# A change to a kernel

A Trainium2 kernel in Tile. Each change is traced through the code before it is run; then its result is given, and at the end why.

## The inputs

From the reference program:

~~~python
D_MODEL = 1024
BATCH = 1
SEQ = 1024
DEPTH = 1
MLA_HEADS = 8
QK_NOPE = 64
QK_ROPE = 32
V_HEAD = 64
Q_LORA = 256
KV_LORA = 128
ROPE_THETA = 10000.0
Q_BLOCK = 128
MLA_WIDTH = MLA_HEADS * V_HEAD
RWKV_HEADS = 8
RWKV_HEAD = 64
RWKV_WIDTH = RWKV_HEADS * RWKV_HEAD
DECAY_LORA = 64
A_LORA = 64
GATE_LORA = 128
GN_EPS = 64e-5
N_BRANCHES = 2
MIX_WIDTH = MLA_WIDTH + RWKV_WIDTH
FFN_HIDDEN = 2816
CONV_WIDTH = 3
NORM_EPS = 1e-6
MLA_COLS = Q_LORA + KV_LORA + QK_ROPE
RWKV_COLS = 3 * RWKV_WIDTH + A_LORA + 2 * DECAY_LORA + 2 * GATE_LORA
GATE_COLS = N_BRANCHES * D_MODEL
IN_COLS = MLA_COLS + RWKV_COLS + GATE_COLS
GLA_HEADS = 4
GLA_DK = 64
GLA_DV = 128
GLA_QK_WIDTH = GLA_HEADS * GLA_DK
GLA_WIDTH = GLA_HEADS * GLA_DV
GATE_RANK = 16
GATE_NORMALIZER = 16.0
CHUNK = 64
CONV_WIDTH_2 = D_MODEL // 2
CONV_GROUPS = 8
CONV_K = 3
MIX_WIDTH_2 = GLA_WIDTH + CONV_WIDTH_2
D_FF = int(math.ceil(8 * D_MODEL / 3 / 256) * 256)
COL_Q = GLA_QK_WIDTH
COL_K = GLA_QK_WIDTH
def setup_inputs(seed=0):
    out = dict(first_inputs(seed))
    for name, value in second_inputs(seed + 1).items():
        if name != "x":
            out[name + "_2"] = value
    return out
def setup_inputs(seed=0):
    import zlib
    import numpy as np
    out = dict(_drawn_inputs(seed))
    spreads = {}
    factors = {'q_a_norm_g': 8.0,
     'kv_a_norm_g': 8.0,
     'qn_norm_g': 8.0,
     'qr_norm_g': 8.0,
     'kn_norm_g': 8.0,
     'kr_norm_g': 8.0,
     'w2': 57.617,
     'ln_x_b': 14.53,
     'ffn_conv_b': 4.086,
     'b_gate_2': 8.0,
     'gla_norm_g_2': 24.45,
     'norm2_g_2': 5.06,
     'norm_f_g_2': 8.028,
     'a0': 6.959,
     'k_k': 5.621,
     'k_a': 5.123,
     'ln_x_g': 5.934,
     'norm_ffn_g': 2.739}
    for name, (base, spread) in spreads.items():
        noise = np.random.default_rng([zlib.crc32(name.encode()), seed]).standard_normal(out[name].shape)
        drawn = base * np.exp(spread * noise) if base else spread * noise
        out[name] = __import__('jax').numpy.asarray(drawn.astype(out[name].dtype))
    for name, factor in factors.items():
        out[name] = (out[name] * factor).astype(out[name].dtype)
    return out
~~~

## The kernel

This version passes the check below. Parts that the changes do not touch are left out, as marked.

~~~python
import math
from contextlib import ExitStack
import numpy as np
import concourse.bass as bass
import concourse.tile as tile
from concourse import mybir
from concourse.masks import make_identity
F32 = mybir.dt.float32
F32R = mybir.dt.float32r
I32 = mybir.dt.int32
AF = mybir.ActivationFunctionType
ALU = mybir.AluOpType
AX = mybir.AxisListType
P = 128
T = 1024
D = 1024
KD = D // P
NCH = 16
FH = 2816
NF = FH // P
NORM_EPS = 1e-6
GN_EPS = 64e-5
DEC = math.exp(-0.5)
QSCALE = 1.0 / math.sqrt(96.0)
HALF = (slice(0, 512), slice(512, 1024))
def _wt(w):
    k, c = w.shape
    return np.ascontiguousarray(w.reshape(k // P, P, c // P, P).transpose(2, 1, 0, 3).reshape(c // P, P, k))
def _cols(v):
    return v.reshape(-1, P).T
GN0 = 7
MS = (0, 1, 4, 5, 6, 7, 2, 3)
LNEXP = "natural_log_exp_and_others"
TANH = "exp_and_others"
SILU = "silu_and_others"
ORDER = (1, 2, 6, 5, 3, 7, 4)
GROUPS = [(0, 4), (4, 4), (8, 3)]
def _wd(w):
    t = w.reshape(NF // 2, 2, P, KD, P).transpose(3, 2, 1, 0, 4)
    return np.concatenate([np.ascontiguousarray(t[:, :, :, p0:p0 + n]).reshape(-1) for p0, n in GROUPS])
ROT = np.concatenate([np.arange(16, 32), np.arange(0, 16)])
def layout(inp):
    a = {k: np.asarray(v) for k, v in inp.items()}
    o = {}
    o["xT"] = np.ascontiguousarray(a["x"][0].T.reshape(KD, P, T))
    o["pos"] = np.ascontiguousarray(a["positions"].reshape(1, T))
    w = a["w_in"][0]
    rw = w[:, 416:2400]
    lo = rw[:, 1536:]
    rope = w[:, 384:416]
    order = [lo[:, 0:128], lo[:, 128:192], rope, rope[:, ROT], lo[:, 192:320], lo[:, 320:448]]
    for j in range(4):
        for b in range(3):
            order.append(rw[:, b * 512 + j * P: b * 512 + (j + 1) * P])
    gt = w[:, 2400:]
    for j in range(8):
        order += [gt[:, j * P:(j + 1) * P], gt[:, D + j * P: D + (j + 1) * P]]
    order += [w[:, :384]]
    o["w_in"] = _wt(np.concatenate(order, 1))
    def mu(v):
        lo = v[1536:]
        parts = [lo[0:128], lo[128:192], np.zeros(64, v.dtype), lo[192:320], lo[320:448]]
        for j in range(4):
            for b in range(3):
                parts.append(v[b * 512 + j * P: b * 512 + (j + 1) * P])
        return _cols(np.concatenate(parts))
    qr, kr = a["qr_norm_g"][0], a["kr_norm_g"][0]
    vec = {
        "g_mix": _cols(a["norm_mix_g"][0]), "g_ffn": _cols(a["norm_ffn_g"][0]),
        "g1_2": _cols(a["norm1_g_2"][0]), "g2_2": _cols(a["norm2_g_2"][0]),
        "mup": mu(a["shift_mu"][0, 0]), "mun": mu(a["shift_mu"][0, 1]),
        "a0": _cols(a["a0"][0]), "w0f": _cols(a["w0"][0, 0]), "w0b": _cols(a["w0"][0, 1]),
        "k_k": _cols(a["k_k"][0]), "k_a": _cols(a["k_a"][0]), "r_k": _cols(a["r_k"][0].reshape(-1)),
# ... lines 74 to 96 left out
    o["wu"] = _wt(a["w_ffn_up"][0])
    o["wd"] = _wd(a["w_ffn_down"][0])
    o["w_in_2"] = _wt(np.concatenate([a["w_in_2"][0][:, :1536], a["w_in_2"][0][:, 1552:]], 1))
    o["w_a_2"] = np.ascontiguousarray(a["w_in_2"][0][:, 1536:1552].reshape(8, P, 16).transpose(1, 0, 2).reshape(P, 128))
# ... lines 101 to 103 left out
    o["wu_2"] = _wt(a["w_ffn_up_2"][0])
    o["wd_2"] = _wd(a["w_ffn_down_2"][0])
    o["gfin"] = _cols(a["norm_f_g_2"]).copy()
    inv = np.float32(10000.0) ** (-np.arange(0, 32, 2, dtype=np.float32) / np.float32(32))
    sg = np.where(np.arange(32) < 16, -1.0, 1.0)
    one = np.ones(32)
    o["cst"] = np.ascontiguousarray(np.stack([
        np.tile(inv, 8), np.concatenate([one, one, one, sg]), np.concatenate([one, one, sg, sg])], 1).astype(np.float32))
    return o
VEC = [("g_mix", 8), ("g_ffn", 8), ("g1_2", 8), ("g2_2", 8), ("mup", 16), ("mun", 16), ("a0", 4), ("w0f", 4), ("w0b", 4),
# ... lines 114 to 116 left out
class Prog:
    def __init__(self, nc, tc, I, O):
        self.nc, self.tc, self.I, self.O = nc, tc, I, O
        self.n, self.aset, self.filler, self.tab = 0, None, [], []
    def nm(self, s):
        self.n += 1
        return f"{s}_{self.n}"
    def acts(self, name):
        if self.aset != name:
            self.aset, old = name, self.tab
            self.pre, self.tab = self.nc.scalar.preload_act_table_set(name).ins, []
            for q in old:
                self.after(self.pre, q)
    def after(self, ins, prev):
        self.tc.add_manual_dep(ins, prev.name, mybir.DependencyInfo(mybir.DependencyClass.NoSync, mybir.DependencyReason.DATA), reason="tables")
    def act(self, tables, *a, **k):
        self.acts(tables)
        ins = self.nc.scalar.activation(*a, **k).ins
        self.after(ins, self.pre)
        self.tab.append(ins)
    def t(self, pool, shape, tag, dt=F32, **kw):
        return pool.tile(shape, dt, tag=tag, name=self.nm(tag), **kw)
    def v(self, name, i=0):
        o = self.voff[name] + i
        return self.vec[:, o:o + 1]
    def split(self, hi, lo, src, lo_eng=None):
        nc = self.nc
        nc.scalar.copy(hi, src)
        (lo_eng or nc.gpsimd).tensor_tensor(out=lo, in0=src, in1=hi, op=ALU.subtract)
    def wload(self, ap, n, lo_eng=None):
        raw = self.t(self.wraw, [P, 1024], "wraw")
        hi = self.t(self.wsp, [P, 1024], "whi", F32R)
        lo = self.t(self.wsp, [P, 1024], "wlo", F32R)
        self.nc.sync.dma_start(out=raw[:, :n], in_=ap)
        self.split(hi[:, :n], lo[:, :n], raw[:, :n], lo_eng)
        return hi, lo
    def mm3(self, ps, w, x, k, nk, m=P, halves=(0, 1), wcol=None):
        nc = self.nc
        whi, wlo = w
        xhi, xlo = x
        c = k * m if wcol is None else wcol
        for n, (a, b) in enumerate(((whi, xhi), (whi, xlo), (wlo, xhi))):
            for h in halves:
                nc.tensor.matmul(ps[:m, h * 512:(h + 1) * 512], a[:, c:c + m], b[:, h * 512:(h + 1) * 512],
                                 start=(k == 0 and n == 0), stop=(k == nk - 1 and n == 2))
    def dense(self, ap, xs, w=None):
        w = w or self.wload(ap, len(xs) * P)
        ps = self.t(self.psA, [P, T], "mm")
        for k in range(len(xs)):
            self.mm3(ps, w, xs[k], k, len(xs))
        return ps
    def rstd(self, out, ss, scale, tmp, eps=None):
        nc = self.nc
        self.act(LNEXP, tmp, ss, AF.Ln, bias=(self.eps if eps is None else eps)[:ss.shape[0], :], scale=scale)
        self.act(LNEXP, out, tmp, AF.Exp, scale=-0.5)
    def consts(self, pool):
# ... lines 173 to 203 left out
        V = lambda n, c: self.vec[:, self.voff[n]:self.voff[n] + c]
# ... lines 205 to 219 left out
    def prologue(self):
        nc = self.nc
        self.rb = self.t(self.hp, [P, T], "rb")
        xs = []
        for k in range(KD):
# ... lines 225 to 229 left out
            nc.scalar.activation(hi, x, AF.Copy, scale=g)
            nc.vector.scalar_tensor_tensor(out=lo, in0=x, scalar=g, in1=hi, op0=ALU.mult, op1=ALU.subtract)
            xs.append((hi, lo))
            if k == 1:
# ... lines 234 to 244 left out
        for h in range(2):
            ss = self.t(self.psB, [P, 512], "s1")
            nc.tensor.matmul(ss, self.ones, acc[:, HALF[h]], start=True, stop=True)
            self.act(LNEXP, tmp[:, HALF[h]], ss, AF.Ln, bias=self.eps, scale=1.0 / D)
        self.act(LNEXP, self.rb, tmp, AF.Exp, scale=-0.5)
        return xs
    def shifted(self, ps, i, pool, tag):
        nc = self.nc
        u = self.t(self.sc, [P, 1040], "sc")[:, :T]
        nc.vector.tensor_tensor(out=u, in0=ps, in1=self.rb, op=ALU.mult)
        o = self.t(pool, [P, 1040] if tag == "sc" else [P, T], tag)[:, :T]
        nc.scalar.activation(o, u, AF.Copy, scale=self.c0[:, i:i + 1])
        nc.vector.scalar_tensor_tensor(out=o[:, 1:], in0=u[:, :T - 1], scalar=self.v("mup", i), in1=o[:, 1:], op0=ALU.mult, op1=ALU.add)
        nc.vector.scalar_tensor_tensor(out=o[:, :T - 1], in0=u[:, 1:], scalar=self.v("mun", i), in1=o[:, :T - 1], op0=ALU.mult, op1=ALU.add)
        return o
    def scr(self):
        return self.t(self.sc, [P, 1040], "sc")
    def mmf(self, ps, lhsT, rhs):
        for h in range(2):
            self.nc.tensor.matmul(ps[:, h * 512:(h + 1) * 512], lhsT, rhs[:, h * 512:(h + 1) * 512], start=True, stop=True)
    def lora(self, i, xs):
        nc = self.nc
        ps = self.dense(self.I["w_in"][i], xs, self.w0 if i == 0 else None)
# ... lines 268 to 282 left out
    def rwkv_proj(self, j, xs):
        return {b: self.shifted(self.dense(self.I["w_in"][4 + 3 * j + b], xs), 4 + 3 * j + b, self.r1u, f"u{b}") for b in (1, 0, 2)}
    def rwkv_prep(self, j, u):
        nc, I, W = self.nc, self.I, self.wlo
# ... lines 287 to 300 left out
        ps = self.t(self.psA, [P, T], "mm")
        self.mmf(ps, W[0:64, 0, js], self.la[0:64])
        at = self.scr()[:, :T]
        self.act(TANH, at, ps, AF.Tanh, bias=self.half["a0"][:, j:j + 1], scale=0.5)
        sq = self.scr()[:, :T]
        nc.scalar.activation(sq, k, AF.Square, scale=self.v("k_k", j))
        ps = self.t(self.psA, [P, T], "mm")
# ... lines 308 to 322 left out
        ps = self.t(self.psA, [P, T], "mm")
# ... lines 324 to 328 left out
        ps = self.t(self.psA, [P, T], "mm")
# ... lines 330 to 432 left out
        ps = [self.t(psum, [P, 512], f"mmf{h}") for h in range(2)]
# ... lines 434 to 446 left out
    def fill(self, n):
        for _ in range(n):
            if self.filler:
                self.filler.pop(0)()
# ... lines 451 to 470 left out
    def mla_prep(self, xs, pool):
        nc, I = self.nc, self.I
# ... lines 473 to 490 left out
        nc.vector.memset(n32, 1.0 / 32)
        def down(i):
            ps = self.dense(I["w_in"][32 + i], xs)
            u = s_()
            nc.vector.tensor_tensor(out=u, in0=ps, in1=self.rb, op=ALU.mult)
            return u
        def ssq(u, lhsT, n, sq=None):
            ps = [self.t(self.psB, [P, 512], "s1") for _ in range(2)]
            for i, x in enumerate(u):
                q = s_() if sq is None else sq
                nc.scalar.activation(q[:n], x[:n], AF.Square)
                for h in range(2):
                    nc.tensor.matmul(ps[h], lhsT, q[:n, h * 512:(h + 1) * 512], start=(i == 0), stop=(i == len(u) - 1))
            return ps
        def norm(out, ps, scale, tmp):
            for h in range(2):
                c = slice(h * 512, (h + 1) * 512)
                self.act(LNEXP, tmp[:, c], ps[h], AF.Ln, bias=self.eps, scale=scale)
            self.act(LNEXP, out, tmp, AF.Exp, scale=-0.5)
        raw = s_()
# ... lines 511 to 517 left out
        rb = s_()
# ... lines 519 to 521 left out
        rb = s_()
# ... lines 523 to 526 left out
        rb = s_()
# ... lines 528 to 542 left out
        def keys(h):
            ps = self.t(self.psA, [P, T], "mm")
            self.mm3(ps, wkv, ckv, 0, 1, wcol=h * 64)
            rb = s_()
            p2 = ssq([ps], self.bones, P, rb)
            yield
            norm(rb, p2, 1.0 / 64, rb)
            nc.vector.scalar_tensor_tensor(out=rb, in0=ps, scalar=self.v("kng"), in1=rb, op0=ALU.mult, op1=ALU.mult)
            nc.sync.dma_start(out=self.d_k[h:h + 2], in_=rb)
# ... lines 552 to 576 left out
    def attention(self, pool, p2):
        nc = self.nc
        def turn(places, shape):
            places.append(places.pop(0))
            return self.t(places[-1][0], shape, places[-1][1])
        first = [self.t(pool, [P, 8, 256], "pt0", F32R, bufs=2)]
        raw = lambda: self.t(pool, [P, T], "raw", bufs=2)
# ... lines 584 to 590 left out
        def scores(h, i):
            st, pr = self.t(p2, [P, 6], "st", bufs=4), self.t(p2, [P, T], "pr")
            if i == 0:
# ... lines 594 to 598 left out
                Q = [self.t(p2, [P, T], f"q{n}", F32R) for n in range(2)]
# ... lines 600 to 607 left out
            Q, K, _ = heads[h]
# ... lines 609 to 662 left out
    def rwkv_scan(self, jj, pool, p2):
# ... lines 664 to 711 left out
        def scaled(d, n, c):
            sw = self.t(pool, [P, 2, P], f"sw{d}")
            nc.gpsimd.tensor_tensor(out=sw, in0=st[d][n], in1=self.wc[:, js, d, c].unsqueeze(2).broadcast_to([P, 2, P]), op=ALU.mult)
            return sw
        blk, nxt = [None, None], [block(0, 0), block(1, 7)]
        for step in range(NCH):
            for d in range(2):
# ... lines 719 to 725 left out
                U = self.t(self.psC, [P, 512], f"c{d}")
# ... lines 727 to 736 left out
                O = U
# ... lines 738 to 763 left out
            yield
    def rwkv_out(self, j, each):
        nc = self.nc
        ys = []
        bo = self.big("bo")
        nc.sync.dma_start(out=bo, in_=self.d_bon[j])
        for d in range(2):
# ... lines 771 to 777 left out
            for h, c in enumerate(HALF):
# ... lines 779 to 782 left out
                nc.vector.scalar_tensor_tensor(out=yy[:, c], in0=ps, scalar=self.v("ln_g", j), in1=bo[:, c], op0=ALU.mult, op1=ALU.add)
            for h, c in enumerate(HALF):
                b = b or self.gbank()
                ps = b.pop(0)
# ... lines 787 to 789 left out
        nc.gpsimd.tensor_tensor(out=ys[0], in0=ys[0], in1=ys[1], op=ALU.add)
        each(j, ys[0])
        yield
    SLOTS = {"r": 3, "w": 4, "l": 4, "t": 8, "k": 2, "x": 28}
    def u(self, tag, dt=F32):
        return self.t(self.U[tag], [P, T], tag, dt)
    def bank(self, tag="b"):
        return self.t(self.PB, [P, 512], tag)
    def wparts(self, ap, n):
        raw, hi, lo = self.u("r"), self.u("w", F32R), self.u("w", F32R)
        self.nc.sync.dma_start(out=raw[:, :n], in_=ap)
        self.split(hi[:, :n], lo[:, :n], raw[:, :n], self.nc.vector)
        return hi, lo
    def dense2(self, aps, xs, order=None, ws=None):
        nk = len(xs)
        order = order or (range(nk),)
        ws = ws or [self.wparts(ap, nk * P) for ap in aps]
        ps = [[self.bank("d"), self.bank("d")] for _ in ws]
        for ks in order:
            for (whi, wlo), p in zip(ws, ps):
                for k in ks:
                    xhi, xlo = xs[k]
                    c = slice(k * P, (k + 1) * P)
                    for n, (a, b) in enumerate(((whi, xhi), (whi, xlo), (wlo, xhi))):
                        for h in range(2):
                            self.nc.tensor.matmul(p[h], a[:, c], b[:, HALF[h]], start=(k == order[0][0] and n == 0),
                                                  stop=(k == order[-1][-1] and n == 2))
        return ps
    def both(self, lhsT, rhs):
        ps = [self.bank(), self.bank()]
        for h in range(2):
            self.nc.tensor.matmul(ps[h], lhsT, rhs[:, HALF[h]], start=True, stop=True)
        return ps
    def flip(self, src):
        ps = [self.bank(), self.bank()]
        for i in range(8):
            self.nc.tensor.transpose(ps[i // 4][:, (i % 4) * P:(i % 4 + 1) * P], src[:, i * P:(i + 1) * P], self.ident)
        return ps
    def rsqrt(self, out, ps, scale):
        nc = self.nc
        for h in range(2):
            self.act(LNEXP, out[:, HALF[h]], ps[h], AF.Ln, bias=self.eps, scale=scale)
        self.act(LNEXP, out, out, AF.Exp, scale=-0.5)
    def sigma(self, tag, i):
        g = self.u(tag)
        self.nc.sync.dma_start(out=g, in_=self.d_gate[i])
        self.act(TANH, g, g, AF.Tanh, bias=self.bgh[:, i:i + 1], scale=0.5)
        return g
    def operand(self, src, tag, f=None):
        if f is None:
            f = self.u("l")
            self.nc.sync.dma_start(out=f, in_=src)
        x = self.u(tag, F32R), self.u(tag, F32R)
        self.split(*x, f, self.nc.vector)
        return x
    def early(self):
        ws = [self.wparts(self.I["w_oa"][0], 512)]
        xs = [self.operand(self.d_oa[k], "t") for k in range(3)]
        ws.append(self.wparts(self.I["w_oa"][1], 512))
        xs.append(self.operand(None, "t", self.last))
        return xs, ws
    def mix(self, other, early):
        nc, I = self.nc, self.I
        self.wlg = self.u("k").rearrange("p (d c) -> p d c", d=2)
        ms = []
        for b, wn in enumerate(("w_oa", "w_ob")):
            if b == 0:
                xs = early[0]
            else:
                xs = [self.operand(self.d_ob[k], "x" if k < 2 else "t") for k in range(4)]
            if b == 0:
                next(other, None)
                nc.sync.dma_start(out=self.wlg, in_=I["wlo"][:, 2:4, :])
                t0 = [self.sigma("x", 2 * j) for j in range(4)]
            for j in range(KD):
                g = t0[j] if b == 0 else self.sigma("l", 2 * j + 1)
                for h, ps in enumerate(self.dense2([I[wn][j]], xs, ws=[early[1][j]] if b == 0 and j < 2 else None)[0]):
                    c = HALF[h]
                    nc.vector.scalar_tensor_tensor(out=g[:, c], in0=g[:, c], scalar=1.0, in1=ps, op0=ALU.add, op1=ALU.mult)
                if b == 0:
# ... lines 870 to 872 left out
                else:
                    nc.gpsimd.tensor_tensor(out=g, in0=g, in1=t0[j], op=ALU.add)
                    hi, lo = self.u("x", F32R), self.u("x", F32R)
                    nc.scalar.activation(hi, g, AF.Copy, scale=0.5)
                    nc.vector.scalar_tensor_tensor(out=lo, in0=g, scalar=0.5, in1=hi, op0=ALU.mult, op1=ALU.subtract)
                    ms.append((hi, lo))
            for _ in other:
                pass
        return ms
    def squares(self, acc, x, first):
        nc = self.nc
        if first:
            nc.scalar.activation(acc, x, AF.Square)
        else:
            sq = self.u("l")
            nc.scalar.activation(sq, x, AF.Square)
            nc.vector.tensor_tensor(out=acc, in0=acc, in1=sq, op=ALU.add)
    def rbcast(self, acc):
        rb = self.u("k")
        self.rsqrt(rb, self.both(self.ones, acc), 1.0 / D)
        return rb
    def packed(self, tag, src, lo_eng):
        o = self.u(tag, F32R)
        self.split(o[:, HALF[0]], o[:, HALF[1]], src, lo_eng)
        return o
    def operands(self, X, a, b):
        sub = lambda o, a, b: self.nc.vector.tensor_tensor(out=o, in0=a, in1=b, op=ALU.subtract)
        L, R = HALF
        X[1].append(self.packed("x", a[:, L], self.nc.vector))
        X[2].append(self.packed("x", b[:, L], self.nc.vector))
        sub(a[:, L], a[:, R], a[:, L])
        X[5].append(self.packed("x", a[:, L], self.nc.vector))
        sub(a[:, L], b[:, R], a[:, L])
        X[6].append(self.packed("x", a[:, L], self.nc.vector))
    def operands2(self, X, n):
        nc = self.nc
        sub = lambda o, a, b: nc.vector.tensor_tensor(out=o, in0=a, in1=b, op=ALU.subtract)
        L, R = HALF
        for i, (a, b) in enumerate(X["pairs"]):
            if n == 7:
                sub(a[:, R], b[:, R], a[:, R])
            elif n == 4:
                sub(b[:, L], a[:, L], b[:, L])
            x = {3: b[:, R], 7: a[:, R], 4: b[:, L]}[n]
            X[n].append(self.packed("x", x, nc.vector))
    def residual(self, ms, w, src, dst, gname, order):
        nc = self.nc
        acc = self.u("k")
        X = {n: [] for n in (*ORDER, "pairs")}
        for i in range(4):
            js, x, pair = (i, i + 4), [self.u("l"), self.u("l")], []
            for n, j in enumerate(js):
                nc.sync.dma_start(out=x[n], in_=src[j])
            if i == 0:
                got = self.dense2([w[j] for j in js], ms, order)
            for n, j in enumerate(js):
                ps = got[n] if i == 0 else self.dense2([w[j]], ms)[0]
                for h in range(2):
                    nc.vector.tensor_tensor(out=x[n][:, HALF[h]], in0=ps[h], in1=x[n][:, HALF[h]], op=ALU.add)
                nc.sync.dma_start(out=dst[j], in_=x[n])
                g = self.u("t")
# ... lines 934 to 938 left out
        return X, self.rbcast(acc)
    def factor(self, n, A):
        tt, sub = self.nc.vector.tensor_tensor, ALU.subtract
        a, b, c, d = A
        if n == 6:
            tt(out=c, in0=c, in1=d, op=ALU.add)
            tt(out=a, in0=c, in1=a, op=sub)
        elif n == 3:
            tt(out=b, in0=b, in1=a, op=sub)
        elif n == 7:
            tt(out=a, in0=d, in1=a, op=sub)
        return {1: a, 2: b, 6: a, 5: c, 3: b, 7: a, 4: d}[n]
    def seven(self, X, wa, wb, first, late="d", extra=(), step=None):
        nc = self.nc
        tt = lambda o, a, b, op: nc.vector.tensor_tensor(out=o, in0=a, in1=b, op=op)
        L, R = HALF
        ra, rb = self.u("r"), self.u("r")
        nc.sync.dma_start(out=ra, in_=wa)
        nc.sync.dma_start(out=rb, in_=wb)
        A, W = (ra[:, L], ra[:, R], rb[:, L], rb[:, R]), {}
        ps, done = {}, set()
        G, V, v = self.u("t"), self.u("t"), self.t(self.U["v"], [P, 512], "v")
        steps = [("p1", (1,), lambda: nc.scalar.copy(v, ps[1])),
                 ("c11", (2, "p1"), lambda: tt(G[:, L], ps[2], v, ALU.add)),
                 ("u2", (6, "c11"), lambda: tt(v, ps[6], v, ALU.add)),
                 ("u4", (5, "u2"), lambda: tt(G[:, R], ps[5], v, ALU.add)),
                 ("c12", (3, "u4"), lambda: tt(G[:, R], ps[3], G[:, R], ALU.add)),
                 ("u3", (7, "u4"), lambda: tt(v, ps[7], v, ALU.add)),
                 ("c22", (5, "u3"), lambda: tt(V[:, R], ps[5], v, ALU.add)),
                 ("c21", (4, "u3"), lambda: tt(V[:, L], v, ps[4], ALU.subtract))]
        steps += [(n, need, lambda go=go: go(G)) for n, need, go in extra]
        plan = [(n, range(4)) for n in ORDER]
        if first:
            plan = [(n, ks) for ks in ((0, 1), (2,), (3,)) for n in ORDER[:4]] + plan[4:]
        for n, ks in plan:
            if ks[0] == 0:
                w = self.packed("w", self.factor(n, A), nc.vector)
                if not X[n]:
                    self.operands2(X, n)
                W[n] = (w, X[n])
                ps[n] = self.bank(late if n in (2, 5, 7) else "d")
            w, x = W[n]
            for k in ks:
                c, d = slice(k * P, (k + 1) * P), slice(512 + k * P, 512 + (k + 1) * P)
                for i, (a, b) in enumerate(((c, L), (c, R), (d, L))):
                    nc.tensor.matmul(ps[n], w[:, a], x[k][:, b], start=(k == 0 and i == 0), stop=(k == 3 and i == 2))
            if ks[-1] == 3:
                done.add(n)
            for name, need, go in steps:
                if name not in done and all(x in done for x in need):
                    go()
                    done.add(name)
            if step:
                step()
        return G, V
    def hidden(self, X, rb, wg, wu, conv):
        nc = self.nc
        tt = lambda e, o, a, b, op: e.tensor_tensor(out=o, in0=a, in1=b, op=op)
        L, R = HALF
        for f in range(NF):
            got = []
            def act(G):
                tt(nc.vector, G, G, rb, ALU.mult)
                s = self.u("t") if conv else G
                if conv:
                    nc.scalar.activation(s, G, AF.Identity, scale=self.v("cw1", f), bias=self.v("cb", f))
                    nc.vector.scalar_tensor_tensor(out=s[:, 1:], in0=G[:, :T - 1], scalar=self.v("cw0", f), in1=s[:, 1:], op0=ALU.mult, op1=ALU.add)
                    nc.vector.scalar_tensor_tensor(out=s[:, :T - 1], in0=G[:, 1:], scalar=self.v("cw2", f), in1=s[:, :T - 1], op0=ALU.mult, op1=ALU.add)
                self.act(SILU, s, s, AF.Silu)
                nc.gpsimd.tensor_tensor(out=s, in0=s, in1=rb, op=ALU.mult)
                got.append(s)
            G, V = self.seven(X, wg[f], wu[f], f == 0, "b", [("act", ("c11", "c12"), act)])
            s = got[0]
            tt(nc.vector, s, V, s, ALU.mult)
            out = lambda i, x: nc.sync.dma_start(out=self.d_m[f // 2, :, i, :], in_=x)
            if f % 2 == 0:
                m0 = s
                out(0, s[:, L])
            else:
                out(1, s[:, L])
                out(4, s[:, R])
                c = self.u("k")
                tt(nc.gpsimd, c[:, L], s[:, R], m0[:, R], ALU.subtract)
                out(5, c[:, L])
                tt(nc.gpsimd, m0[:, R], m0[:, R], m0[:, L], ALU.subtract)
                out(3, m0[:, R])
                tt(nc.gpsimd, c[:, R], s[:, R], m0[:, R], ALU.subtract)
                out(2, c[:, R])
                tt(nc.gpsimd, m0[:, L], c[:, R], s[:, L], ALU.subtract)
                out(6, m0[:, L])
    def down(self, src, wd, each):
        nc = self.nc
        tt = lambda e, o, a, b, op: e.tensor_tensor(out=o, in0=a, in1=b, op=op)
        L, R = HALF
        def load(gi, i):
            p0, n = GROUPS[gi]
            got = [[], []]
            for p in range(p0, p0 + n):
                raw = self.u("l")
                m = min(2, 7 - i)
                nc.sync.dma_start(out=raw[:, :m * 512], in_=self.d_m[p, :, i:i + m, :].rearrange("p n t -> p (n t)"))
                for q in range(m):
                    got[q].append(self.packed("x", raw[:, HALF[q]], nc.vector))
            return {ORDER[i + q]: got[q] for q in range(m)}
        x, nxt = {}, {}
        for i in (0, 2, 4, 6):
            nxt.update(load(0, i))
        o = 0
        for gi, (p0, n) in enumerate(GROUPS):
            last, X, nxt = gi == len(GROUPS) - 1, nxt, {}
            e = n * P
            for j in range(4):
                if gi == 0:
                    for q in (j, j + 4):
                        x[q] = self.u("t")
                        nc.sync.dma_start(out=x[q], in_=src[q])
                A = []
                for q in (j, j + 4):
                    w = self.u("r")
                    oq = o + q * P * 2 * e
                    nc.sync.dma_start(out=w[:, :2 * e], in_=wd[oq:oq + P * 2 * e].rearrange("(p c) -> p c", p=P))
                    A += [w[:, :e], w[:, e:2 * e]]
                x0, x1 = x[j], x[j + 4]
                v = self.t(self.U["v"], [P, 512], "v")
                for i, k in enumerate(ORDER):
                    w = self.u("w", F32R)
                    self.split(w[:, :e], w[:, e:2 * e], self.factor(k, A), nc.vector)
                    ps = self.bank("b" if k in (2, 5, 7) else "d")
                    for q in range(n):
                        c, d = slice(q * P, (q + 1) * P), slice(e + q * P, e + (q + 1) * P)
                        for r, (a, b) in enumerate(((c, L), (c, R), (d, L))):
                            nc.tensor.matmul(ps, w[:, a], X[k][q][:, b], start=(q == 0 and r == 0), stop=(q == n - 1 and r == 2))
                    add = lambda e, o, a: tt(e, o, o, a, ALU.add)
                    if k == 1:
                        nc.scalar.copy(v, ps)
                        add(nc.vector, x0[:, L], ps)
                    elif k == 2:
                        add(nc.vector, x0[:, L], ps)
                    elif k == 6:
                        add(nc.vector, v, ps)
                        add(nc.gpsimd, x0[:, R], v)
                    elif k == 5:
                        add(nc.vector, x0[:, R], ps)
                        add(nc.vector, x1[:, R], ps)
                    elif k == 3:
                        add(nc.vector, x0[:, R], ps)
                        if last:
                            each(j, x0)
                    elif k == 7:
                        add(nc.vector, v, ps)
                        add(nc.vector if last and j == 3 else nc.gpsimd, x1[:, R], v)
                        add(nc.gpsimd, x1[:, L], v)
                    else:
                        tt(nc.vector, x1[:, L], x1[:, L], ps, ALU.subtract)
                        if last:
                            each(j + 4, x1)
                    if not last:
                        if j == 2 and i == 0:
                            nxt.update(load(gi + 1, 0))
                        if j == 3 and i in (1, 3, 5):
                            nxt.update(load(gi + 1, i + 1))
            o += KD * P * 2 * e
    def block2(self, X, rb):
        nc, I = self.nc, self.I
        W = I["w_in_2"]
        L, R = HALF
        tt = lambda e, o, a, b, op: e.tensor_tensor(out=o, in0=a, in1=b, op=op)
        cmask = self.t(self.gs, [P, P], "cmask", bufs=1)
        nc.vector.memset(cmask, 0.0)
        for b in range(2):
            nc.vector.tensor_copy(cmask[b * 64:b * 64 + 64, b * 64:b * 64 + 64], self.gmask[0][b * 64:b * 64 + 64, 64:128])
        wgu = self.t(self.gs, [16, 256], "wgu", bufs=1)
        nc.scalar.dma_start(out=wgu, in_=I["w_gu_2"])
        a = self.u("k")
        units = []
        def step():
            while units and next(units[0], self) is self:
                units.pop(0)
        def proj(i, j, first=False):
            got = self.seven(X, W[i], W[j], first, extra=[("rb", ("c11", "c12"), lambda G: tt(nc.vector, G, G, rb, ALU.mult))], step=step)
            tt(nc.vector, got[1], got[1], rb, ALU.mult)
            return got
        def kept(dst, x):
            nc.sync.dma_start(out=dst, in_=x)
        def ranks():
            raw, w = self.u("r"), self.u("w", F32R)
            nc.sync.dma_start(out=raw[:, :P], in_=I["w_a_2"])
            w3, r3 = w[:, :KD * 48].rearrange("p (k c) -> p k c", c=48), raw[:, :P].rearrange("p (k c) -> p k c", c=16)
            nc.scalar.copy(w3[:, :, 0:16], r3)
            nc.vector.tensor_tensor(out=w3[:, :, 32:48], in0=r3, in1=w3[:, :, 0:16], op=ALU.subtract)
            nc.vector.tensor_tensor(out=w3[:, :, 16:32], in0=r3, in1=r3, op=ALU.subtract)
            parts = [[(k, X[1][k]) for k in range(4)] + [(4 + k, X[2][k]) for k in range(4)],
                     [(k, X[n][k]) for k in range(4) for n in (1, 5)] + [(4 + k, X[3][k]) for k in range(4)]]
            for h, todo in enumerate(parts):
                ps = self.bank("d")
                for n, (k, x) in enumerate(todo):
                    nc.tensor.matmul(ps[:48], w3[:, k, :], x[:, L], start=(n == 0), stop=False)
                    nc.tensor.matmul(ps[:48], w3[:, k, :], x[:, R], start=False, stop=(n == len(todo) - 1))
                nc.scalar.copy(a[:16, HALF[h]], ps[32:48])
                tt(nc.vector, a[:16, HALF[h]], ps[:16], a[:16, HALF[h]], ALU.add)
            tt(nc.vector, a[:16], a[:16], rb[:16], ALU.mult)
        def silu(i):
            for n, x in enumerate(proj(8 + 2 * i, 9 + 2 * i)):
                e = self.u("t")
                self.act(LNEXP, e, x, AF.Exp, scale=-1.0)
                self.act(LNEXP, e, e, AF.Ln, bias=1.0)
                self.act(LNEXP, e, e, AF.Exp, scale=-1.0)
                tt(nc.vector, x, x, e, ALU.mult)
                kept(self.d_g2[2 * i + n], x)
        def conv(j):
            u, c = proj(16 + j, 20 + j)
            tt(nc.vector, u, u, c, ALU.mult)
            nc.scalar.activation(c, u, AF.Copy, scale=self.v("c22", j))
            nc.vector.scalar_tensor_tensor(out=c[:, 1:], in0=u[:, :T - 1], scalar=self.v("c21", j), in1=c[:, 1:], op0=ALU.mult, op1=ALU.add)
            nc.vector.scalar_tensor_tensor(out=c[:, 2:], in0=u[:, :T - 2], scalar=self.v("c20", j), in1=c[:, 2:], op0=ALU.mult, op1=ALU.add)
            kept(self.d_cv[j], c)
        def gated(i):
            out = []
            for n, b in enumerate(proj(12 + 2 * i, 13 + 2 * i)):
                c = self.u("t")
                nc.sync.dma_start(out=c, in_=self.d_cv[2 * i + n])
                tt(nc.vector, b, b, c, ALU.mult)
                out.append(b)
            return out
        def store(dst, n0, got):
            for n, x in enumerate(got):
                kept(dst[n0 + n], x)
        store(self.d_qk, 0, proj(0, 2, True))
# ... lines 1167 to 1178 left out
        conv(3)
        last = gated(1)
        while units:
            step()
        ms = [None] * KD
        for j in MS:
            f = last[j - 2] if j in (2, 3) else self.u("l")
            if j not in (2, 3):
                nc.sync.dma_start(out=f, in_=self.d_mx[j])
            hi, lo = self.u("x", F32R), self.u("x", F32R)
            self.split(hi, lo, f, nc.vector)
            ms[j] = (hi, lo)
        return ms
    def gla(self, i, hf, a, wgu, cmask):
        nc = self.nc
        H, (L, R) = HALF[hf], HALF
        by = lambda x: x.rearrange("p (c t) -> p c t", t=64)
        qk, vv = self.u("t"), self.u("l")
# ... lines 1197 to 1200 left out
        la, e = s[:, L], s[:, R]
        ps = self.bank()
        nc.tensor.matmul(ps, wgu[:, i * P:(i + 1) * P], a[:16, H], start=True, stop=True)
        nc.scalar.activation(e, ps, AF.Abs, bias=self.v("bg2", i))
        nc.vector.tensor_scalar(out=la, in0=ps, scalar1=self.v("bg2", i), scalar2=0.0, op0=ALU.add, op1=ALU.min)
        self.act(LNEXP, e, e, AF.Exp, scale=-1.0)
        self.act(LNEXP, e, e, AF.Ln, bias=1.0)
        nc.vector.tensor_tensor(out=la, in0=la, in1=e, op=ALU.subtract)
        yield
        s2 = self.u("l")
# ... lines 1211 to 1218 left out
        nc.vector.scalar_tensor_tensor(out=q, in0=q, scalar=0.125, in1=e, op0=ALU.mult, op1=ALU.mult)
        nc.vector.tensor_tensor(out=by(kd), in0=c3[:, :, 63:64].broadcast_to([P, 8, 64]), in1=c3, op=ALU.subtract)
        self.act(LNEXP, kd, kd, AF.Exp, scale=1.0 / 16)
        nc.vector.tensor_tensor(out=kd, in0=k, in1=kd, op=ALU.mult)
# ... lines 1223 to 1226 left out
        turned = []
        for src, dst in ((kd, kv[:, L]), (vv[:, L], kv[:, R]), (vv[:, R], vo[:, L])):
            ps = self.bank()
            for m in range(4):
                nc.tensor.transpose(ps[:, m * P:(m + 1) * P], src[:, m * P:(m + 1) * P], self.ident)
            nc.scalar.copy(dst, ps)
            turned.append(dst)
            yield
        kst, vtm = turned[0], turned[1:]
        S = self.u("t").rearrange("p (c v) -> p c v", v=P)
# ... lines 1237 to 1241 left out
        nk = 8 if hf == 0 else 7
        ps = [self.bank(), self.bank()]
        pos = lambda c: ps[c % 2][:, c // 2 * P:(c // 2 + 1) * P]
        for c in range(nk):
# ... lines 1246 to 1255 left out
        for h in range(2):
            hs = slice(h * 64, h * 64 + 64)
            pc = self.bank()
            g = self.u("l")
            for m in range(4):
# ... lines 1261 to 1264 left out
            yield
            pq = self.bank()
            for m in range(4):
                tk = slice(m * P, (m + 1) * P)
                nc.tensor.matmul(pq[:, tk], vtm[h][:, tk], g[:, tk], start=True, stop=False)
                for u in range(2):
                    c = 2 * m + u
                    nc.tensor.matmul(pq[:, c * 64:c * 64 + 64], S[:, c, :][hs], q[hs, c * 64:c * 64 + 64], start=False, stop=(u == 1))
            o = g[:, R]
            nc.scalar.copy(o, pq)
            nc.gpsimd.tensor_tensor(out=g[:, L], in0=o, in1=o, op=ALU.mult)
            yield
            ps = self.bank()
            nc.tensor.matmul(ps, self.ones, g[:, L], start=True, stop=True)
            self.act(LNEXP, g[:, L], ps, AF.Ln, bias=self.eps, scale=1.0 / P)
            self.act(LNEXP, g[:, L], g[:, L], AF.Exp, scale=-0.5)
            nc.vector.scalar_tensor_tensor(out=o, in0=o, scalar=self.v("glag"), in1=g[:, L], op0=ALU.mult, op1=ALU.mult)
            nc.vector.tensor_tensor(out=o, in0=o, in1=gg[:, HALF[h]], op=ALU.mult)
            nc.sync.dma_start(out=self.d_mx[4 + 2 * i + h][:, H], in_=o)
            yield
    def back(self, other, early):
        nc, I = self.nc, self.I
        ms = self.mix(other, early)
        X, rb = self.residual(ms, I["w_merge"], I["xT"], self.d_x1, "g_ffn", ((0, 1, 2, 3, 4, 5), (6,), (7,)))
        self.hidden(X, rb, I["wg"], I["wu"], True)
        acc, xg = [], {}
        X2 = {n: [] for n in ORDER}
        def operand(j, x):
            nc.sync.dma_start(out=self.d_x2[j], in_=x)
            if not acc:
                acc.append(self.u("k"))
            g = self.u("l") if j == KD - 1 else x
            if g is not x:
                nc.scalar.activation(g, x, AF.Copy, scale=self.v("g1_2", j))
            self.squares(acc[0], x, j == 0)
            if g is x:
                nc.scalar.activation(g, x, AF.Copy, scale=self.v("g1_2", j))
            xg[j] = g
            if j > 3:
                self.operands(X2, xg[j - 4], g)
        self.down(self.d_x1, I["wd"], operand)
        rb = self.rbcast(acc[0])
        X2["pairs"] = [(xg[j], xg[j + 4]) for j in range(4)]
        ms = self.block2(X2, rb)
        X, rb = self.residual(ms, I["w_out_2"], self.d_x2, self.d_x1, "g2_2", (MS[:4], MS[4:6], MS[6:]))
        self.hidden(X, rb, I["wg_2"], I["wu_2"], False)
        gf = self.t(self.gs, [P, KD], "gf", bufs=1)
        nc.scalar.dma_start(out=gf, in_=I["gfin"])
        out = [self.u("x") for _ in range(KD)]
        acc2 = []
        def turned(j, x):
            for h, ps in enumerate(self.flip(x)):
                for i in range(4):
                    nc.vector.tensor_copy(out[4 * h + i][:, j * P:(j + 1) * P], ps[:, i * P:(i + 1) * P])
        late = []
        def final(j, x):
            if not acc2:
                acc2.append(self.u("k"))
            g = x
            if j == KD - 1:
                g = self.u("l")
                nc.vector.tensor_scalar(out=g, in0=x, scalar1=gf[:, j:j + 1], scalar2=None, op0=ALU.mult)
            self.squares(acc2[0], x, j == 0)
            if g is x:
                nc.scalar.activation(g, x, AF.Copy, scale=gf[:, j:j + 1])
            late.append((j, g))
            if j:
                turned(*late.pop(0))
        self.down(self.d_x1, I["wd_2"], final)
        turned(*late.pop(0))
        ps = self.bank()
        for i in range(8):
            nc.tensor.matmul(ps[:, i:i + 1], acc2[0][:, i * P:(i + 1) * P], self.ones[:, 0:1], start=True, stop=True)
        r = self.t(self.gs, [P, KD], "rfin", bufs=1)
        self.rstd(r, ps[:, 0:KD], 1.0 / D, r)
        for i in range(8):
            o = out[i]
            if i % 3 == 1:
                nc.scalar.activation(o, o, AF.Copy, scale=r[:, i:i + 1])
            else:
                nc.vector.tensor_scalar(out=o, in0=o, scalar1=r[:, i:i + 1], scalar2=None, op0=ALU.mult)
            nc.sync.dma_start(out=self.O["out"][i * P:(i + 1) * P, :], in_=o)
    def body(self):
        nc, tc, I = self.nc, self.tc, self.I
        pool = lambda n, b=1, side=None, **kw: tc.tile_pool(name=n, bufs=b, side=side, reuse_waits="tile", **kw)
        PS = bass.MemoryType.PSUM
        with ExitStack() as ctx:
            dr = ctx.enter_context(tc.tile_pool(name="dr", bufs=1, space=bass.MemoryType.DRAM))
            dt = lambda n, s, d=F32: setattr(self, n, self.t(dr, s, n, d))
            dt("d_gate", [16, P, T])
            for n in ("d_ar", "d_bk"):
                dt(n, [4, 2, P, NCH, P])
            dt("d_n", [4, 2, P, T])
            dt("d_x", [4, 2, P, T])
            dt("d_y", [4, 2, P, NCH, 64])
            dt("d_v", [4, 64, NCH, P])
            dt("d_bon", [4, P, T])
            dt("d_ot", [4, 2, P, 8, P])
            dt("d_oa", [4, P, T])
            dt("d_ob", [4, P, T])
            dt("d_x1", [8, P, T])
            dt("d_x2", [8, P, T])
            dt("d_m", [NF // 2, P, 7, 512])
            dt("d_g2", [4, P, T])
            dt("d_mx", [KD, P, T])
# ... lines 1370 to 1389 left out
            C, B = ExitStack(), ExitStack()
            self.ri = C.enter_context(pool("ri", side="right"))
            self.r1k = B.enter_context(pool("r1k", side="right"))
            self.wlo = self.t(self.r1k, [P, 2, 512], "wlora")
            nc.sync.dma_start(out=self.wlo, in_=I["wlo"][:, 0:2, :])
            self.r1 = B.enter_context(pool("r1", side="right"))
            self.r1u = B.enter_context(pool("r1u", 2, side="right"))
            self.sc = B.enter_context(pool("sc", 4, side="right"))
            for i in range(2):
                self.lora(i, xs)
# ... lines 1400 to 1402 left out
            NG = 12
# ... lines 1404 to 1412 left out
            B.close()
            with pool("mla", side="right") as p1, pool("sc1", 9, side="right") as self.sc, pool("fsp1", 1, side="right") as fsp:
                self.rwkv_inv(3)
                self.fp = (self.fp[0], fsp, *self.fp[2:])
# ... lines 1417 to 1423 left out
            self.gs = ctx.enter_context(pool("gs", 2))
            with pool("at2", 2, side="right") as p2, pool("gn", side="right") as gn, pool("at", side="right") as p1, \
                    pool("psA2", 2, space=PS) as psA, pool("psD2", 1, space=PS) as psD:
                self.big = lambda tag: self.t(gn, [P, T], tag, bufs=2 if tag == "fin" else 1)
# ... lines 1428 to 1451 left out
            self.PB = ctx.enter_context(pool("pb", 4, space=PS))
            self.big, self.gbank = (lambda tag: self.u("x")), (lambda: [self.bank()])
            self.back(done, early)
def kernel(**inputs):
    import concourse.bacc as _bacc
    from concourse.bass_utils import run_bass_kernel_spmd
    arrays = layout(inputs)
    nc = _bacc.Bacc("TRN2", target_bir_lowering=False, num_devices=1)
    I = {n: nc.dram_tensor(n, a.shape, mybir.dt.from_np(a.dtype), kind="ExternalInput").ap() for n, a in arrays.items()}
    O = {"out": nc.dram_tensor("out", (T, D), F32, kind="ExternalOutput").ap()}
    with tile.TileContext(nc, schedule_with_timeline_sim=True) as tc:
        Prog(nc, tc, I, O).body()
    r = run_bass_kernel_spmd(nc, [arrays], core_ids=[0])
    return r.results[0]["out"].reshape(1, T, D)
~~~

## The check

Each version is built for the chip and then run in the instruction-level simulator with its race detector on. The run must end, and the outputs must be finite and agree with the reference within bounds. A version can fail by a data race, a semaphore race, a deadlock, NaN or inf, wrong values, a read of memory that it has not written, or a refusal by the build. The simulator fills memory that was never written with NaN and refuses most reads of bytes that still belong to an earlier tile. Tile gives a tile its slot at its first write; tiles of one tag take their slots in the order in which the code first writes them, while other ready work may be reordered; a deadlock over slots is found when the kernel is built.

## Change 1, to the kernel above

~~~diff
--- before.py
+++ after.py
@@ -34,7 +34,7 @@
 TANH = "exp_and_others"
 SILU = "silu_and_others"
 ORDER = (1, 2, 6, 5, 3, 7, 4)
-GROUPS = [(0, 4), (4, 4), (8, 3)]
+GROUPS = [(0, 3), (3, 4), (7, 4)]
 def _wd(w):
     t = w.reshape(NF // 2, 2, P, KD, P).transpose(3, 2, 1, 0, 4)
     return np.concatenate([np.ascontiguousarray(t[:, :, :, p0:p0 + n]).reshape(-1) for p0, n in GROUPS])
@@ -1005,7 +1005,6 @@
                     nc.vector.scalar_tensor_tensor(out=s[:, 1:], in0=G[:, :T - 1], scalar=self.v("cw0", f), in1=s[:, 1:], op0=ALU.mult, op1=ALU.add)
                     nc.vector.scalar_tensor_tensor(out=s[:, :T - 1], in0=G[:, 1:], scalar=self.v("cw2", f), in1=s[:, :T - 1], op0=ALU.mult, op1=ALU.add)
                 self.act(SILU, s, s, AF.Silu)
-                nc.gpsimd.tensor_tensor(out=s, in0=s, in1=rb, op=ALU.mult)
                 got.append(s)
             G, V = self.seven(X, wg[f], wu[f], f == 0, "b", [("act", ("c11", "c12"), act)])
             s = got[0]
@@ -1026,10 +1025,11 @@
                 out(2, c[:, R])
                 tt(nc.gpsimd, m0[:, L], c[:, R], s[:, L], ALU.subtract)
                 out(6, m0[:, L])
-    def down(self, src, wd, each):
+    def down(self, src, wd, rb, each):
         nc = self.nc
         tt = lambda e, o, a, b, op: e.tensor_tensor(out=o, in0=a, in1=b, op=op)
         L, R = HALF
+        V, G = nc.vector, nc.gpsimd
         def load(gi, i):
             p0, n = GROUPS[gi]
             got = [[], []]
@@ -1038,60 +1038,80 @@
                 m = min(2, 7 - i)
                 nc.sync.dma_start(out=raw[:, :m * 512], in_=self.d_m[p, :, i:i + m, :].rearrange("p n t -> p (n t)"))
                 for q in range(m):
-                    got[q].append(self.packed("x", raw[:, HALF[q]], nc.vector))
+                    got[q].append(self.packed("x", raw[:, HALF[q]], V))
             return {ORDER[i + q]: got[q] for q in range(m)}
-        x, nxt = {}, {}
+        y, nxt = {}, {}
         for i in (0, 2, 4, 6):
             nxt.update(load(0, i))
         o = 0
         for gi, (p0, n) in enumerate(GROUPS):
-            last, X, nxt = gi == len(GROUPS) - 1, nxt, {}
+            first, last, X, nxt = gi == 0, gi == len(GROUPS) - 1, nxt, {}
             e = n * P
             for j in range(4):
-                if gi == 0:
-                    for q in (j, j + 4):
-                        x[q] = self.u("t")
-                        nc.sync.dma_start(out=x[q], in_=src[q])
+                old = []
+                for q in (j, j + 4):
+                    if first:
+                        y[q] = self.u("t")
+                    if last:
+                        old.append(self.u("l"))
+                        nc.sync.dma_start(out=old[-1], in_=src[q])
                 A = []
                 for q in (j, j + 4):
                     w = self.u("r")
                     oq = o + q * P * 2 * e
                     nc.sync.dma_start(out=w[:, :2 * e], in_=wd[oq:oq + P * 2 * e].rearrange("(p c) -> p c", p=P))
                     A += [w[:, :e], w[:, e:2 * e]]
-                x0, x1 = x[j], x[j + 4]
+                y0, y1 = y[j], y[j + 4]
                 v = self.t(self.U["v"], [P, 512], "v")
+                ps = {}
+                side = V if last and j == 3 else G
+                def whole(q, x, c):
+                    tt(V, x[:, c], x[:, c], rb[:, c], ALU.mult)
+                    tt(V, x, x, old[q // 4], ALU.add)
+                    each(q, x)
                 for i, k in enumerate(ORDER):
                     w = self.u("w", F32R)
-                    self.split(w[:, :e], w[:, e:2 * e], self.factor(k, A), nc.vector)
-                    ps = self.bank("b" if k in (2, 5, 7) else "d")
+                    self.split(w[:, :e], w[:, e:2 * e], self.factor(k, A), V)
+                    ps[k] = self.bank("b" if k in (2, 5, 7) else "d")
                     for q in range(n):
                         c, d = slice(q * P, (q + 1) * P), slice(e + q * P, e + (q + 1) * P)
                         for r, (a, b) in enumerate(((c, L), (c, R), (d, L))):
-                            nc.tensor.matmul(ps, w[:, a], X[k][q][:, b], start=(q == 0 and r == 0), stop=(q == n - 1 and r == 2))
+                            nc.tensor.matmul(ps[k], w[:, a], X[k][q][:, b], start=(q == 0 and r == 0), stop=(q == n - 1 and r == 2))
                     add = lambda e, o, a: tt(e, o, o, a, ALU.add)
+                    pk = ps[k]
                     if k == 1:
-                        nc.scalar.copy(v, ps)
-                        add(nc.vector, x0[:, L], ps)
+                        nc.scalar.copy(v, pk)
+                        if not first:
+                            add(V, y0[:, L], pk)
                     elif k == 2:
-                        add(nc.vector, x0[:, L], ps)
+                        tt(V, y0[:, L], pk, v if first else y0[:, L], ALU.add)
+                        if last:
+                            tt(side, y0[:, L], y0[:, L], rb[:, L], ALU.mult)
                     elif k == 6:
-                        add(nc.vector, v, ps)
-                        add(nc.gpsimd, x0[:, R], v)
+                        add(V, v, pk)
+                        if not first:
+                            add(G, y0[:, R], v)
                     elif k == 5:
-                        add(nc.vector, x0[:, R], ps)
-                        add(nc.vector, x1[:, R], ps)
+                        tt(V, y0[:, R], pk, v if first else y0[:, R], ALU.add)
+                        if not first:
+                            add(V, y1[:, R], pk)
                     elif k == 3:
-                        add(nc.vector, x0[:, R], ps)
+                        add(V, y0[:, R], pk)
                         if last:
-                            each(j, x0)
+                            whole(j, y0, R)
                     elif k == 7:
-                        add(nc.vector, v, ps)
-                        add(nc.vector if last and j == 3 else nc.gpsimd, x1[:, R], v)
-                        add(nc.gpsimd, x1[:, L], v)
+                        add(V, v, pk)
+                        if first:
+                            tt(V, y1[:, R], ps[5], v, ALU.add)
+                        else:
+                            add(side, y1[:, R], v)
+                            add(G, y1[:, L], v)
+                        if last:
+                            tt(side, y1[:, R], y1[:, R], rb[:, R], ALU.mult)
                     else:
-                        tt(nc.vector, x1[:, L], x1[:, L], ps, ALU.subtract)
+                        tt(V, y1[:, L], v if first else y1[:, L], pk, ALU.subtract)
                         if last:
-                            each(j + 4, x1)
+                            whole(j + 4, y1, L)
                     if not last:
                         if j == 2 and i == 0:
                             nxt.update(load(gi + 1, 0))
@@ -1302,7 +1322,7 @@
             xg[j] = g
             if j > 3:
                 self.operands(X2, xg[j - 4], g)
-        self.down(self.d_x1, I["wd"], operand)
+        self.down(self.d_x1, I["wd"], rb, operand)
         rb = self.rbcast(acc[0])
         X2["pairs"] = [(xg[j], xg[j + 4]) for j in range(4)]
         ms = self.block2(X2, rb)
@@ -1330,7 +1350,7 @@
             late.append((j, g))
             if j:
                 turned(*late.pop(0))
-        self.down(self.d_x1, I["wd_2"], final)
+        self.down(self.d_x1, I["wd_2"], rb, final)
         turned(*late.pop(0))
         ps = self.bank()
         for i in range(8):
~~~

### Trace

1. Hunks in diff order.
 - `GROUPS` becomes `[(0, 3), (3, 4), (7, 4)]`. It sets the packing in `_wd`, the weight offsets, and the number of tag "x" tiles per group.
 - `hidden`: the gpsimd multiply of `s` by `rb` is removed (tag "t", `rb` in tag "k").
 - `down` takes `rb`. The eight tag "t" tiles `y` are no longer loaded from `src`. Instead `old` (tag "l", two per `j`) is loaded in the last group.
 - `ps` becomes a dict. The first group writes `y` straight from PSUM and `v`. `whole` scales, adds `old` and calls `each`.
 - Both callers pass `rb`.

2. Weights and indices. 3 + 4 + 4 = 11 = `NF // 2`, and `_wd` follows the same list. `o += KD * P * 2 * e` gives 8·128·2·384 for group 0 and 8·128·2·512 for the other two. `w[:, :2 * e]` is at most 1024 columns. Layout and offsets agree.

3. Does the Winograd algebra hold?
 - First group: `y0[L] = p2 + p1`. At 6, `v = p1 + p6`. `y0[R] = p5 + v`, then `+ p3`. At 7, `v += p7` and `y1[R] = ps[5] + v`. At 4, `y1[L] = v - p4`.
 - Later groups add p1 and p2 to `y0[L]`; v, p5 and p3 to `y0[R]`; p5 and v to `y1[R]`; and v minus p4 to `y1[L]`. The sums match the old ones.
 - `tt(V, y1[:, R], ps[5], v, ALU.add)` has one PSUM input, which VectorE may take. Every half of every `y` is written in group 0 before an accumulate reads it.

4. Is moving `rb` legal? `rb` comes from a matmul with `self.ones`, so it is the same on all partitions and varies only with the token. The product contracts over features, so a factor per token commutes with it. The convolution in `hidden` acts on G, which is still multiplied by `rb` first; V is never convolved.
 - In the last group `y0[L]` is scaled at 2 after p1 and p2, and `y0[R]` in `whole(j, y0, R)`.
 - `y1[R]` is scaled at 7 and `y1[L]` in `whole(j + 4, y1, L)`. Each half is scaled once, after its last term.
 - `old[q // 4]` is 0 for j and 1 for j+4. The `side` multiplies on gpsimd touch SBUF only.

5. Slots of "k" (2). `rb` now lives through `down`, beside `acc[0]` or `acc2[0]`: two tiles. The `c` tiles of `hidden` are released by their DMAs. `rbcast` allocates the next `rb` after the last `whole` has read the old one. Tag "k" closes.

6. Slots of "l" (4). In the last group there are two `old`, one `sq`, and at j=7 a `g`. The last `whole` leaves at most `g` and `sq` with `old[1]` on its way out. No load uses "l" there. It fits.

7. Slots of "x" (28). Group 0 holds 7·3 = 21 and groups 1 and 2 hold 7·4 = 28 each. `load(1, 0)` at j=2 wants 8 with 7 free, and `load(2, 0)` wants 8 with 0 free. Their splits simply wait for X[1], and in `load(2, 0)` also for X[2], to be released after `ORDER` entries 1 and 2 at j=3. No matmul of j=2 or j=3 in the current group waits on those new tiles, so they drain.

8. What else takes "x" in the last group? First call: `operand` runs `self.operands`, four `packed("x", ...)` per pair. With 28 tiles live these wait until j=3. They hold no PSUM bank, and no later matmul of the group depends on them (each j has its own pair of `y`). The first `down` drains.

9. Second call, `final`: `out = [self.u("x") for _ in range(KD)]` gets slots at its first writes, in `turned`. The calls run final(0), final(4), final(1), final(5), and so on. final(0) only appends; final(4), at the end of j=0, runs turned(0). It flips into two "b" banks, then does `nc.vector.tensor_copy(out[4 * h + i]...)`, the first write of all eight `out` tiles.
 - All 28 "x" slots hold X of group 2, and each X tile has its last reader at j=3. `out[0]` therefore cannot get a slot before the entry-1 matmuls of j=3.
 - Both banks of turned(0) stay held: 2 of the 4 in `pool("pb", 4, space=PS)` under tag "b".

10. Next trip, j=1. Entries 2 and 5 use the two remaining "b" banks and release them (`ps[5]` is read again at 7 only in the first group). Entry 3 calls `whole(1, y0, R)`, then final(1), then turned(4). Its flip takes the last two "b" banks, and their copies go to the same blocked `out` tiles. All four "b" banks are held. Entry 7 of j=1 needs a "b" bank and comes later in the tag's order, so it cannot pass.

11. Can other work overtake and reach entry 1 of j=3, which uses a "d" bank? Its weights need a "w" slot (4). In code order from the block: w7 of j=1 is held, since its matmul has no bank. For j=2, w1 can pass, w2 is held, w6 can pass, w5 is held, w3 can pass, w7 is held. That makes four held "w" tiles: j=1's 7 and j=2's 2, 5 and 7. The "w" tile of j=2 entry 4 has no slot, and that of j=3 entry 1 comes after it.
 - The cycle is: the `out` copies wait for an X tile; X waits for j=3; j=3 waits for "w"; "w" waits for matmuls that wait for "b"; "b" waits for the `out` copies.

12. Does this count condemn the passing code too? There the last group has n=3: 21 live, 7 free. `out[0]` to `out[6]` get slots and only `out[7]` waits, so each flip leaves just one bank stuck. turned(0), turned(4), turned(1) and turned(5) fill the four banks only at j=2 entry 3. The blocked weights are then just w7 of j=2. w4 can pass, j=3's w1 gets a slot, and "d" still has room beside the held entry 3 and entry 4 results. The entry-1 matmuls run and release three X tiles, `out[7]` gets its slot, and the cycle opens. The count agrees with the passing code, and reordering `GROUPS` removes that margin.

13. The unprinted creation of `self.U` is taken to follow `SLOTS`, with 28 for "x". 49 listed slots of 4 KiB are already 196 KiB of the roughly 208 KiB that the Trainium skill's SBUF page calls usable, so eight more "x" slots would not fit.

14. Weighing. Algebra, scaling, reads before writes, and tags "k" and "l" close. The one fault is the slot cycle over "x", "b" and "w" in the second `down`. It follows from code-order slots on any schedule and would be met while the kernel is built, before any value exists. The forecast is a deadlock over slots.

Verdict before the run: it deadlocks (chance of passing: 4 in 100).

### Result

The version deadlocked.

~~~text
DeadlockException: Deadlock detected!
Tile x_3944_23656 (needed by I-25115, InstTensorCopy from kernel.py::1338) is waiting for a slot of tag 'x' of pool 'ux' (bufs=28); all of that tag's slots are held by x_4145_24598, x_4146_24601, x_4148_24606, x_4149_24609, x_4151_24614, x_4152_24617, x_4154_24622, x_4155_24625, x_4176_24780, x_4177_24783, x_4179_24788, x_4180_24791, x_4182_24796, x_4183_24799, x_4185_24804, x_4186_24807, x_4192_24850, x_4193_24853, x_4195_24858, x_4196_24861, x_4198_24866, x_4199_24869, x_4201_24874, x_4202_24877, x_4208_24920, x_4210_24925, x_4212_24930, x_4214_24935.
Tile b_4259_25252 (needed by I-25253, InstMatmult from kernel.py::1079) is waiting for a slot of tag 'b' of pool 'pb' (bufs=4); all of that tag's slots are held by b_4238_25105, b_4239_25106, b_4256_25230, b_4257_25231.
Tile w_4285_25456 (needed by I-25457, InstTensorCopy from kernel.py::144) is waiting for a slot of tag 'w' of pool 'uw' (bufs=4); all of that tag's slots are held by w_4258_25248, w_4272_25337, w_4276_25375, w_4283_25435.
If the tiles on a line above must be live at the same time, raise bufs= for their tag or give some of them another tag.
  line 1482, in kernel: with tile.TileContext(nc, schedule_with_timeline_sim=True) as tc:
~~~

## Trying a fix

Steps 9 to 11 found this: x_3944 is an `out` tile, behind all 28 "x" slots; b_4238/4239 and b_4256/4257 are the two flips' banks; b_4259 and w_4285 wait behind four each. Repair: flip only after group 2's readers free eight "x" slots, keeping `GROUPS`.

~~~diff
--- before.py
+++ after.py
@@ -1349,5 +1349,5 @@
                 nc.scalar.activation(g, x, AF.Copy, scale=gf[:, j:j + 1])
             late.append((j, g))
-            if j:
+            while j == 3 and late:
                 turned(*late.pop(0))
         self.down(self.d_x1, I["wd_2"], rb, final)
~~~

`final(3)` comes after entry 3 of the last trip; entries 1 and 2 alone free eight "x" slots, enough for every `out` tile. No earlier matmul queues behind a flip's bank. The seven waiting sources sit in "t" tiles that live anyway, and source 7 is still flipped after `down`. Tags "k" and "l" gain nothing. The remaining risk is a value or race fault hidden by the build's stop; the algebra closes, so passing is likely. Chance of passing: 90 in 100.

The patched version passed the check.

The run confirms that the build orders the instructions and that the values hold with `GROUPS` and the moved `rb` both kept; the patched version was not run on a chip. The patch cures the fault. It gives up an overlap: five of the flips, those of sources 0, 4, 1, 5 and 2, may no longer start in the trips before j=3; the flip of source 6 already came after entry 3 of that trip. No other printed place needs mending: the `packed` tiles of `operands` hold no bank while they wait.

## Why change 1 failed

The rule that decides the case stands under "The check": a tile gets its slot at its first write, and tiles of one tag are first written in code order. An instruction that waits for such a slot keeps the PSUM banks it reads, so the wait spreads to later users of tag "b" and from there to the weights. Before the change, a last group of three pairs left seven "x" slots free, and each flip stranded one bank instead of two.

On a chip. The build stops while the instructions are being ordered, so no program exists and nothing reaches a chip.

The trace in hindsight. Steps 9 to 11 decided it and hold. One detail is false: step 12 says "beside the held entry 3 and entry 4 results". With n=3 in the last group, three "b" banks are stranded before `turned(5)`, and the fourth serves entries 2 and 5 of j=2 in turn. Entry 3's result is therefore added and freed, and only entry 4's waits, on `v`. The conclusion of step 12 stands. Step 13 took the unprinted bufs of `self.U` from `SLOTS`; the message confirms 28 for "x" and 4 for "w". The algebra of steps 3 and 4 is borne out by the patched version, which keeps it.

To carry over. When a change alters how many tiles of a shared tag are live at a given point, count them where another user of that tag first writes. If fewer slots are free than that user needs, follow the PSUM banks and weight slots its waiting instructions hold up to the matmul that would release the first tile.
